# A change to a kernel

A Trainium2 kernel in Tile. Each change is traced through the code before it is run; then its result is given, and at the end why.

## The inputs

From the reference program:

~~~python
D_MODEL = 1024
BATCH = 1
SEQ = 256
DEPTH = 2
HEAD_DIM = 64
Q_BLOCK = 128
GLA_HEADS = 4
GLA_DK = 64
GLA_DV = 128
GLA_GATE_RANK = 16
GLA_GATE_TAU = 16.0
GLA_CHUNK = 64
DSA_HEADS = 8
IDX_HEADS = 8
IDX_DIM = 64
DSA_TOPK_MAX = 256
FOX_HEADS = 8
FORGET_BIAS_MEAN = 2.0
DIL_HEADS = 8
DIL_PATTERNS = ((128, 1), (512, 4), (2048, 16))
REL_BUCKETS = 32
REL_MAX_DIST = 2048
REL_HEADS = 8
D_FF = 2816
N_EXPERTS = 8
TOP_K = 2
D_FF_EXPERT = 3584
ALPHA = (2 * DEPTH) ** 0.25
BETA = (8 * DEPTH) ** -0.25
LN_EPS = 1e-5
AB_SPLITS = (GLA_HEADS * GLA_DK, GLA_HEADS * GLA_DK, GLA_HEADS * GLA_DV, GLA_HEADS * GLA_DV, GLA_GATE_RANK,
             DSA_HEADS * HEAD_DIM, DSA_HEADS * HEAD_DIM, DSA_HEADS * HEAD_DIM,
             IDX_HEADS * IDX_DIM, IDX_DIM, IDX_HEADS)
CD_SPLITS = (FOX_HEADS * HEAD_DIM, FOX_HEADS * HEAD_DIM, FOX_HEADS * HEAD_DIM, FOX_HEADS,
             DIL_HEADS * HEAD_DIM, DIL_HEADS * HEAD_DIM, DIL_HEADS * HEAD_DIM)
W_AB = sum(AB_SPLITS)
def setup_inputs(seed=0):
    out = dict(first_inputs(seed))
    for name, value in second_inputs(seed + 1).items():
        if name != "x":
            out[name + "_2"] = value
    return out
def setup_inputs(seed=0):
    import zlib
    import numpy as np
    out = dict(_drawn_inputs(seed))
    spreads = {}
    factors = {'b_gate_a': 4.054,
     'g_norm_a': 8.0,
     'b_forget': 33.664,
     'mix_norm_g_2': 5.167,
     'conv_b_2': 9.813,
     'conv_ln_g_2': 18.81,
     'conv_ln_b_2': 19.562,
     'ffn_norm_g_2': 3.972,
     'final_norm_g_2': 7.738}
    for name, (base, spread) in spreads.items():
        noise = np.random.default_rng([zlib.crc32(name.encode()), seed]).standard_normal(out[name].shape)
        drawn = base * np.exp(spread * noise) if base else spread * noise
        out[name] = jnp.asarray(drawn.astype(out[name].dtype))
    for name, factor in factors.items():
        out[name] = (out[name] * factor).astype(out[name].dtype)
    return out
~~~

## The kernel

This version passes the check below. Parts that the changes do not touch are left out, as marked.

~~~python
import math
from contextlib import ExitStack
import numpy as np
import concourse.bass as bass
import concourse.tile as tile
from concourse import mybir
from concourse._compat import with_exitstack
F32 = mybir.dt.float32
F32R = mybir.dt.float32r
BF16 = mybir.dt.bfloat16
I32 = mybir.dt.int32
U32 = mybir.dt.uint32
# ... lines 13 to 15 left out
P = 128
# ... lines 17 to 27 left out
class Buffers:
    def __init__(self):
        self.pools = []
    def add(self, pool, tag, n, until, since=0):
        self.pools.append((pool, tag, n, until, [(since, -1)] * n))
    def pick(self, i, done):
# ... lines 34 to 36 left out
        pool, tag, _, _, used = min(free, key=lambda p: p[4][-p[2]][0])
        used.append((i, i))
        return pool, tag
class Stream:
# ... lines 41 to 51 left out
        self.after = ()
        self.load_after = None
        self.before = {}
# ... lines 55 to 69 left out
    def _split(self, pool):
# ... lines 71 to 73 left out
        wh = pool.tile([P, 2048], F32R, tag="wh", name="wh")
        wl = pool.tile([P, 2048], F32R, tag="wl", name="wl")
# ... lines 76 to 82 left out
    def resume(self, after=(), n=None):
        self.after = after
# ... lines 85 to 88 left out
    def take(self):
        if self.first:
            with self.tc.high_priority():
                self._fill()
        else:
            self._fill()
        self.n_used += 1
        return self.ready.pop(0)
# ... lines 97 to 114 left out
def tile_model(ctx, tc, io, out):
# ... lines 116 to 118 left out
    rawp = ctx.enter_context(tc.tile_pool(name="rawp", bufs=R_RAW))
    wp = ctx.enter_context(tc.tile_pool(name="wp", bufs=N_SPLIT))
# ... lines 121 to 147 left out
    ws = Stream(tc, rawp, wp, order, native=[second + i for i in NATIVE2])
# ... lines 149 to 155 left out
    def mmt(name="mm"):
        return bank("mm", name)
    def mm(o, l, r, start, stop):
        return nc.tensor.matmul(o, l, r, start=start, stop=stop, skip_group_check=True)
    def mm3(o, lh, ll, rh, rl, start, stop):
        mm(o, lh, rh, start, False)
        mm(o, lh, rl, False, False)
        return mm(o, ll, rh, False, stop)
    def split_to(oh, ol, src):
        high = nc.scalar.activation(oh, src, AF.Copy)
        return high, nc.vector.tensor_tensor(ol, src, oh.bitcast(F32), op=ALU.subtract)
    def tok(tt):
        return slice(tt * P, (tt + 1) * P)
    def half(nh):
        return slice(nh * 512, (nh + 1) * 512)
    pows = []
    def load_small(t, ap):
        with tc.issue_after(pows[-1].ins) if pows else ExitStack():
            nc.gpsimd.dma_start(t, ap)
    def load_const(pool, name):
        ap = io[name]
        t = pool.tile(list(ap.shape), F32, tag=name, name=name, bufs=1)
        load_small(t, ap)
        return t
    def bcast(pool, ap, name):
        t = pool.tile([P, D], F32, tag=name, name=name, bufs=1)
        load_small(t, ap.partition_broadcast(P))
        return t
    def times32(t):
        nc.gpsimd.tensor_scalar(t, t, 32.0, None, op0=ALU.mult)
        return t
    def ln_params(pool, gi):
        return bcast(pool, io["ln_g"][gi], "lng"), bcast(pool, io["ln_b"][gi], "lnb")
    def transpose_tile(src, group, use):
        for kk in range(2):
            pt = bank(group, "ptr")
            for j in range(4):
                nc.tensor.transpose(pt[:, tok(j)], src[:, tok(kk * 4 + j)], ident)
            done = use(kk, pt.rearrange("p (j t) -> p j t", j=4))
        return done
    def parts_of(xT, tt, full=None):
        def split(kk, v):
            ks = slice(kk * 4, kk * 4 + 4)
            return split_to(xT[0][:, ks, tok(tt)], xT[1][:, ks, tok(tt)], v)
        vs = []
        def copy_first(kk, v):
            vs.append(v)
            nc.scalar.activation(full[:, kk * 4:kk * 4 + 4, tok(tt)], v, AF.Copy)
            if kk == 1:
# ... lines 205 to 215 left out
    def take8():
        return [w if w is None else w.rearrange("p (k n) -> p k n", k=8) for w in ws.take()]
    def take2():
        return [w.rearrange("p (k n) -> p k n", k=2) for w in ws.take()]
    def proj_cols(xT, full=None, group="mm"):
        wh, wl = take8()
        o = bank(group, "pc")
        for ct in range(2):
            for k in range(8):
                oc = o[:, ct * 256:(ct + 1) * 256]
                if wl is None:
                    mm(oc, wh[:, k, tok(ct)], full[:, k, :], k == 0, k == 7)
                else:
                    mm3(oc, wh[:, k, tok(ct)], wl[:, k, tok(ct)], xT[0][:, k, :], xT[1][:, k, :], k == 0, k == 7)
        return o.rearrange("p (c t) -> p c t", c=2)
    def proj_native(parts, full, n):
        for _ in range(n):
            def part(tt, w=take8()[0], o=mmt("pc")):
                for ct in range(2):
                    for k in range(8):
                        last = mm(o[:, ct * 256 + tt * P:ct * 256 + (tt + 1) * P], w[:, k, tok(ct)], full[:, k, tok(tt)],
                                  k == 0, k == 7)
                return last, o.rearrange("p (c t) -> p c t", c=2)
            parts.append(part)
    def proj_tok(xT, n=1, group="mm"):
        w_ = [take8() for _ in range(n)]
        o_ = [bank(group, "pt") for _ in range(n)]
        for tt in range(2):
            for (wh, wl), o in zip(w_, o_):
                for k in range(8):
                    mm3(o[:, tt * 256:(tt + 1) * 256], xT[0][:, k, tok(tt)], xT[1][:, k, tok(tt)],
# ... lines 247 to 252 stand in the diff
            for i, (a, b) in enumerate(((0, 0), (0, 1), (1, 1), (1, 0))):
                mm(o[:8, :T], w[a][:, k, :], xT[b][:, k, :], k == 0 and i == 0, k == 7 and i == 3)
        s_ = pool.tile([8, T], F32, tag="psm", name="psm", bufs=1)
        nc.vector.tensor_copy(s_, o[:8, :T])
        def turn():
            r = mmt(name)[:, :16].rearrange("p (t h) -> p t h", t=2)
            for tt in range(2):
                nc.tensor.transpose(r[:, tt, :], s_[:, tok(tt)], ident[:8, :8])
            return r
        return turn
    def out_mms(acc, oT, w, k0, tt, first, last):
        for nh in range(2):
            for kk in range(2):
                mm3(acc[nh], oT[0][:, k0 + kk, tok(tt)], oT[1][:, k0 + kk, tok(tt)],
                    w[0][:, kk, half(nh)], w[1][:, kk, half(nh)], first and kk == 0, last and kk == 1)
    def new_acc(t):
        return [bank("acc%d" % t, "acc%d" % nh) for nh in range(2)]
    def rstd_of(var, eps, scale=1.0, n=1, parts=None):
        v = sp.tile([P, n], F32, tag="rs_a%d" % n, name="rs_a")
        if parts is not None:
            t = sp.tile([P, 1], F32, tag="rs_v", name="rs_v")
            nc.gpsimd.tensor_scalar(t, parts[:, 0:1], eps / scale, None, op0=ALU.add)
            nc.gpsimd.tensor_tensor(v, parts[:, 1:2], t, op=ALU.add)
        else:
            nc.gpsimd.tensor_scalar(v, var, scale, eps, op0=ALU.mult, op1=ALU.add)
# ... lines 278 to 280 left out
    def residual_ln(pool, x, acc, params, xn, tt, use, n_r=2):
        with tc.high_priority():
            return _residual_ln(pool, x, acc, params, xn, tt, use, n_r)
    def _residual_ln(pool, x, acc, params, xn, tt, use, n_r):
# ... lines 285 to 287 left out
        for nh in range(2):
            nc.vector.scalar_tensor_tensor(r[:, half(nh)], x[:, tt, half(nh)], ALPHA, acc[nh],
                                           op0=ALU.mult, op1=ALU.add, accum_out=s2[:, nh:nh + 1])
        nmu = sp.tile([P, 1], F32, tag="nmu", name="nmu")
        nc.vector.scalar_tensor_tensor(nmu, s2[:, 0:1], s2[:, 1:2], mrow, op0=ALU.add, op1=ALU.mult)
# ... lines 293 to 295 left out
        for nh in range(2):
            c = half(nh)
            nc.vector.scalar_tensor_tensor(r[:, c], r[:, c], nmu, g[:, c], op0=ALU.add, op1=ALU.mult)
            done = nc.vector.scalar_tensor_tensor(xn[:, tt, c], r[:, c], rs, b[:, c], op0=ALU.mult, op1=ALU.add)
# ... lines 300 to 302 left out
    def rms_tile(h, g, o):
# ... lines 304 to 306 left out
        rs = rstd_of(None, 1e-6, 1.0 / D, parts=ss)
        for nh in range(2):
            c = half(nh)
            nc.vector.scalar_tensor_tensor(o[:, c], h[:, c], rs, g[:, c], op0=ALU.mult, op1=ALU.mult)
    def ffn(fp, fr, fw, xT, n, finish):
        accs = [new_acc(0), new_acc(1)]
        ws.more(3 * n, (fr, "wraw", 4), late=True)
        ws.wider(3 * n, fw, 1, True)
        ws.first = False
        def gate(shape, h1, h3):
            s1 = fp.tile(shape, F32, tag="s1", name="s1")
            nc.scalar.activation(s1, h1, AF.Silu)
            a = fp.tile(shape, F32, tag="a", name="a")
            nc.vector.tensor_tensor(a, s1, h3, op=ALU.mult)
            return a
        def parts(a):
            ah = fp.tile([P, 2, T], F32R, tag="ah", name="ah")
            al = fp.tile([P, 2, T], F32R, tag="al", name="al")
            split_to(ah, al, a)
            return ah, al
        a = gate([P, 2, 256], *proj_tok(xT, 2))
        for j in range(1, n):
            h1 = proj_cols(xT)
            if j == 1:
                pt = mmt("pa")
                for ft in range(2):
                    for tt in range(2):
                        nc.tensor.transpose(pt[:, tok(ft * 2 + tt)], a[:, tt, tok(ft)], ident)
                aT = parts(pt.rearrange("p (f t) -> p f t", f=2))
            nxt = parts(gate([P, 2, T], h1, proj_cols(xT)))
# ... lines 337 to 342 left out
        for tt in range(2):
# ... lines 344 to 361 left out
    def attention(mk, mkT, qT, kT, v, strip, extra, oT, k0, lg="lg", on_act=False):
        zs = {}
        def scores(tt, q):
# ... lines 365 to 376 left out
            for j in range(2):
# ... lines 378 to 382 left out
                for i in range(2):
                    h = (2 * q + i) * 2 + j
                    nc.vector.tensor_tensor_reduce(z[:, i, :S], lgs[j][:, i, :S], strip(h)[:, 256 - S:], 1.0, -3e38,
                                                   op0=ALU.add, op1=ALU.max, accum_out=mx[:, i:i + 1])
                nc.vector.tensor_scalar(nm, mx, -1.0, None, op0=ALU.mult)
# ... lines 388 to 391 left out
                for i in range(2):
                    if on_act:
                        nc.scalar.activation(z[:, i, :S], z[:, i, :S], AF.Copy, scale=rs[:, i:i + 1])
                    else:
                        nc.vector.tensor_scalar(z[:, i, :S], z[:, i, :S], rs[:, i:i + 1], None, op0=ALU.mult)
                zs[tt, q].append(z)
        def values(tt, q):
            pTs = []
            for z in zs.pop((tt, q)):
                pt = bank("ppt", "ppt")
                for i in range(2):
                    for st in range(tt + 1):
                        nc.tensor.transpose(pt[:, tok(i * (tt + 1) + st)], z[:, i, tok(st)], ident)
                pT = mkT([P, 4 * P], "pT")
                n = 2 * (tt + 1) * P
                nc.scalar.activation(pT[:, :n], pt[:, :n], AF.Copy)
                pTs.append(pT)
            po = bank("po", "po")[:, :T].rearrange("p (i t) -> p i t", i=2)
            for i in range(2):
                for st in range(tt + 1):
                    for j in range(2):
                        h = (2 * q + i) * 2 + j
                        mm(po[j * 64:(j + 1) * 64, i, :], v[:, st, h * 64:(h + 1) * 64],
                           pTs[j][:, tok(i * (tt + 1) + st)], st == 0, st == tt)
            c = slice(k0 + 2 * q, k0 + 2 * q + 2)
            split_to(oT[0][:, c, tok(tt)], oT[1][:, c, tok(tt)], po)
        return scores, values
    STEPS = ((0, 0), (0, 1), (1, 0), (1, 1))
    class Mix:
        def __init__(self, oT, finish):
            self.oT, self.finish = oT, finish
            self.w, self.acc = [], [None, None]
        def part(self, tt, i):
# ... lines 425 to 428 left out
            out_mms(self.acc[tt], self.oT, self.w[i], 2 * i, tt, i == 0, i == 3)
            if i == 3:
                self.finish(tt, self.acc[tt])
    def neg_log_sigmoid(mk, o, xin, shape):
        ab, e, u, c = [mk(shape, "ls" + n) for n in ("ab", "e", "u", "c")]
        nc.scalar.activation(ab, xin, AF.Abs)
        nc.scalar.activation(c, xin, AF.Copy)
        nc.scalar.activation(e, ab, AF.Exp, scale=-1.0)
        nc.vector.tensor_tensor(ab, ab, c, op=ALU.subtract)
        nc.vector.tensor_scalar(u, e, 1.0, None, op0=ALU.add)
        nc.vector.tensor_scalar(c, u, -1.0, None, op0=ALU.add)
        nc.vector.tensor_tensor(e, e, c, op=ALU.subtract)
        nc.scalar.activation(u, u, AF.Ln)
        nc.scalar.activation(c, u, AF.Exp, scale=-1.0)
        nc.vector.tensor_scalar(ab, ab, 0.5, None, op0=ALU.mult)
        nc.vector.tensor_tensor(e, e, c, op=ALU.mult)
        nc.vector.tensor_tensor(u, u, ab, op=ALU.add)
        nc.vector.tensor_tensor(o, u, e, op=ALU.add)
    x = xp.tile([P, 2, D], F32, tag="b8", name="x0")
    ident = cp.tile([P, P], F32, tag="ident", name="ident")
    with tc.high_priority():
        nc.sync.dma_start(ident, io["c_ident"])
        for tt in range(2):
            ws.load_after = nc.sync.dma_start(x[:, tt], io["x"][tok(tt), :])
# ... lines 453 to 456 left out
    xT = new_xT()
    for tt in range(2):
        transpose_tile(x[:, tt], "mm", parts_of(xT, tt))
    tabs = load_const(cp, "tabs")
    cs = load_const(cp, "c_causal")
    nident = cp.tile([P, P], BF16, tag="nident", name="nident")
    nc.vector.tensor_scalar(nident, ident, NEG, None, op0=ALU.mult)
    with tc.tile_pool(name="l0", bufs=1) as lp:
        def t2(shape, name):
            return lp.tile(shape, F32, tag="t2", name=name, bufs=4)
        oT = new_oT()
        c01 = load_const(lp, "c_c01")
        sel = lp.tile([P, 2, 256], BF16, tag="sel", name="sel")
        qT = lp.tile([P, 4, T], F32, tag="qT", name="qT")
        kT = lp.tile([P, 4, T], F32, tag="kT", name="kT")
        vb = lp.tile([P, 2, 512], F32, tag="vb", name="vb")
        with tc.tile_pool(name="gla", bufs=1) as gp:
# ... lines 474 to 480 stand in the diff
            oh = t2([33, 384], "oh")
            nc.gpsimd.dma_start(oh, io["c_oh"][:, 0, :])
            ws.first = True
            misc = proj_cols(xT)
            kiT = gp.tile([P, T], F32, tag="kiT", name="kiT")
            nc.scalar.activation(kiT, misc[:, 0, :], AF.Copy)
            gw = gp.tile([P, T], F32, tag="gw", name="gw")
            nc.gpsimd.memset(gw[0:32, :], 1.0)
            nc.vector.tensor_copy(gw[0:16, :], misc[0:16, 1, :])
            nc.vector.tensor_copy(gw[32:40, :], misc[32:40, 1, :])
            qiT = gp.tile([P, 4, T], F32, tag="qiT", name="qiT")
            for i in range(2):
                o = proj_cols(xT)
                nc.scalar.activation(qiT[:, 2 * i:2 * i + 2, :], o, AF.Copy)
            wi = gp.tile([P, 2, 8], F32, tag="wi", name="wi")
            pw = mmt("pw")
            for tt in range(2):
                nc.tensor.transpose(pw[:, tt * 8:(tt + 1) * 8], gw[32:40, tok(tt)], ident[32:40, 32:40])
# ... lines 499 to 501 left out
            for tt in range(2):
                S = P * (tt + 1)
                sc = gp.tile([P, 256], F32, tag="sc", name="sc", bufs=2)
                first = True
                for q in range(2):
                    pis = [bank("acc", "pi").rearrange("p (i s) -> p i s", i=2) for _ in range(2)]
                    for i in range(2):
                        for j in range(2):
                            r = slice(j * 64, j * 64 + 64)
                            mm(pis[j][:, i, :S], qiT[r, 2 * q + i, tok(tt)], kiT[r, :S], True, True)
                    for j in range(2):
                        rl = g2([P, 2, 256], "rl")
                        nc.scalar.activation(rl[:, :, :S], pis[j][:, :, :S], AF.Relu)
                        for i in range(2):
                            h = (2 * q + i) * 2 + j
                            nc.vector.scalar_tensor_tensor(sc[:, :S], rl[:, i, :S], wi[:, tt, h:h + 1],
                                                           cs[:, 256 - S:] if first else sc[:, :S],
                                                           op0=ALU.mult, op1=ALU.add)
                            first = False
                for r in range(8):
                    m8 = sp.tile([P, 8], F32, tag="m8", name="m8")
                    nc.vector.max(m8, sc[:, :S])
                    nc.vector.match_replace(sc[:, :S], m8, sc[:, :S], -3e38)
                nc.vector.scalar_tensor_tensor(sel[:, tt, :S], sc[:, :S], -3e38, c01[:, 256 - S:],
                                               op0=ALU.not_equal, op1=ALU.max)
            pg = mmt("pg")
            for tt in range(2):
# ... lines 529 to 544 stand in the diff
            for tt in range(2):
                QK = gp.tile([P, 2, 7, P], F32, tag="QK", name="QK")
# ... lines 547 to 568 stand in the diff
                for lp2 in range(4):
                    pas = [bank("acc", "pA").rearrange("p (l a t) -> p l a t", l=2, a=2) for _ in range(2)]
                    for l in range(2):
                        lv = lp2 * 2 + l
                        for pr in range(2):
                            for j in range(2):
                                r = slice(j * 64, j * 64 + 64)
                                if lv < 7:
                                    mm(pas[j][:, l, pr, :], QK[r, pr, lv, :], QK[r, pr, lv, :], True, True)
                                else:
                                    mm(pas[j][:, l, pr, :], kaT[r, pr, tok(tt)], qaT[r, pr, tok(tt)], True, True)
                    for j in range(2):
                        for l in range(2):
                            nc.vector.copy_predicated(at[:, 2 * j:2 * j + 2, :],
                                                      cM[:, lp2 * 2 + l, None, :].to_broadcast([P, 2, P]).bitcast(U32),
                                                      pas[j][:, l])
                AT.append(at)
            for i in range(2):
                nc.scalar.activation(qT[:, 2 * i:2 * i + 2, :], proj_cols(xT), AF.Copy, scale=0.125)
            cross = g2([P, 4, P], "cross")
            pxs = [mmt("pX")[:, :T].rearrange("p (a t) -> p a t", a=2) for _ in range(2)]
            for pr in range(2):
                for j in range(2):
                    r = slice(j * 64, j * 64 + 64)
                    mm(pxs[j][:, pr, :], xl[0][r, pr, :], xl[1][r, pr, :], True, True)
            for j in range(2):
                nc.vector.tensor_copy(cross[:, 2 * j:2 * j + 2, :], pxs[j])
            for tt in range(2):
                po = bank("acc", "pog")
                for h in range(4):
                    a = 2 * (h % 2) + h // 2
                    mm(po[:, tok(h)], AT[tt][:, a, :], va[:, tt, tok(h)], True, tt == 0)
                    if tt == 1:
                        mm(po[:, tok(h)], cross[:, a, :], va[:, 0, tok(h)], False, True)
                ss = sp.tile([P, 4], F32, tag="ssg", name="ssg")
                o_s = g2([P, 4, P], "o_s")
                sq = g2([P, P], "sq")
                nc.scalar.activation(o_s, po.rearrange("p (h v) -> p h v", h=4), AF.Copy)
# ... lines 607 to 609 left out
                for h in range(4):
                    nc.vector.scalar_tensor_tensor(o_s[:, h, :], o_s[:, h, :], rs[:, h:h + 1], sg[:, tt, tok(h)],
                                                   op0=ALU.mult, op1=ALU.mult)
                pt = mmt("pgt")
                for h in range(4):
                    nc.tensor.transpose(pt[:, tok(h)], o_s[:, h, :], ident)
                split_to(oT[0][:, 0:4, tok(tt)], oT[1][:, 0:4, tok(tt)], pt.rearrange("p (h t) -> p h t", h=4))
            for i in range(2):
                nc.scalar.activation(kT[:, 2 * i:2 * i + 2, :], proj_cols(xT), AF.Copy)
        with tc.tile_pool(name="t0", bufs=1) as tp, tc.tile_pool(name="t0w", bufs=2) as wo:
            lnp = ln_params(tp, 0)
            oh = tp.tile([33, 2, 384], F32, tag="oh", name="oh")
            nc.gpsimd.dma_start(oh, io["c_oh"][:, 1:3, :])
            ws.wider(6, wo, 2)
            xn = xp.tile([P, 2, D], F32, tag="b8", name="xn")
            xT2 = new_xT()
            scores, values = attention(t2, lambda sh, n: tp.tile(sh, F32, tag=n, name=n, bufs=2), qT, kT, vb,
                                       lambda h: strip[:, h, :], lambda h, tt: (nident, sel[:, tt, :P * (tt + 1)]), oT, 4)
            mix = Mix(oT, lambda tt, acc: residual_ln(tp, x, acc, lnp, xn, tt, parts_of(xT2, tt), 1))
            for i in range(2):
                scores(0, i)
                nc.scalar.activation(vb[:, :, i * 256:(i + 1) * 256], proj_tok(xT, group="pj"), AF.Copy)
# ... lines 632 to 637 left out
            ws.first = False
# ... lines 639 to 644 left out
            xT = xT2
            x = xn
            rows += [make_rows(t2, oh[:, i, :], i, i + 1) for i in range(2)]
    with tc.tile_pool(name="f0", bufs=2) as fp, tc.tile_pool(name="f0r", bufs=4) as fr, tc.tile_pool(name="f0w", bufs=1) as fw:
# ... lines 649 to 653 left out
        for e in range(NE):
            load_small(xg_d[e * 256:(e + 1) * 256].rearrange("(p t) (h c) -> p (t h) c", p=P, h=2),
                                zero[:, None, :].to_broadcast([P, 4, 512]))
        load_small(yg_d[ZROW:ZROW + 1].rearrange("o (h c) -> o h c", h=2), zero[0:1, None, :].to_broadcast([1, 2, 512]))
        xn = xp.tile([P, 2, D], F32, tag="b8", name="xn")
        xT2 = new_xT()
        ffn(fp, fr, fw, xT, NF, lambda tt, acc: residual_ln(fp, x, acc, lnp, xn, tt, parts_of(xT2, tt)))
        x, xT = xn, xT2
    def choose(tt, pr):
# ... lines 663 to 666 left out
        nc.vector.tensor_copy(lgt, pr)
# ... lines 668 to 675 left out
        nc.vector.tensor_scalar(off, sel[:, tt, :], -1e4, 1e4, op0=ALU.mult, op1=ALU.add)
        nc.vector.tensor_tensor(pos[:, tt, :], pq, off, op=ALU.add)
        nc.vector.tensor_scalar(nm, m8[:, 0:1], -1.0, None, op0=ALU.mult)
        nc.scalar.activation(ex, lgt, AF.Exp, bias=nm, scale=1.0)
        nc.vector.tensor_tensor(ex, ex, sel[:, tt, :], op=ALU.mult)
        nc.vector.tensor_reduce(dn, ex, axis=AX.X, op=ALU.add)
        nc.vector.reciprocal(rd, dn)
        nc.vector.tensor_scalar(comb[:, tt, :], ex, rd, None, op0=ALU.mult)
    def rows_of(tt):
        wk, bad = [sp.tile([P, 8], F32, tag="r8" + n, name=n) for n in ("rwk", "bad")]
        m8 = sp.tile([P, 8], F32, tag="r8rm", name="rm8")
        nc.vector.tensor_tensor(wk, eoff, pos[:, tt, :], op=ALU.subtract)
        nc.vector.max(m8, wk)
        nc.vector.tensor_scalar(ri[:, tt, :], m8[:, 0:2], -1.0, None, op0=ALU.mult)
        nc.vector.tensor_scalar(bad, pos[:, tt, :], float(P), -2e4, op0=ALU.is_ge, op1=ALU.mult)
        nc.vector.scalar_tensor_tensor(wk, eoff, 0.5, pos[:, tt, :], op0=ALU.mult, op1=ALU.subtract)
        nc.vector.tensor_tensor(wk, wk, bad, op=ALU.add)
        nc.vector.tensor_scalar(wk[:, NE - 1:NE], wk[:, NE - 1:NE], -2e4, None, op0=ALU.add)
        nc.vector.max(m8, wk)
        nc.vector.tensor_scalar(rg[:, tt, :], m8[:, 0:2], -1.0, float(ZROW), op0=ALU.mult, op1=ALU.min)
        for k in range(2):
            nc.vector.scalar_tensor_tensor(bad, wk, m8[:, k:k + 1], comb[:, tt, :], op0=ALU.is_equal, op1=ALU.mult,
# ... lines 698 to 700 left out
    wrr = load_const(mp, "w_r")
    tri = mp.tile([P, 2, P], BF16, tag="tri", name="tri")
    iota = load_const(mp, "c_iota")
# ... lines 704 to 706 left out
    ri = mp.tile([P, 2, 2], I32, tag="ri", name="ri")
    rg = mp.tile([P, 2, 2], I32, tag="rg", name="rg")
    gk = mp.tile([P, 2, 2], F32, tag="gk", name="gk")
    eoff = mp.tile([P, 8], F32, tag="eoff", name="eoff")
    for e in range(NE):
        nc.gpsimd.memset(eoff[:, e:e + 1], -256.0 * e)
    mr0 = spans.enter_context(tc.tile_pool(name="mr0", bufs=2))
    ws.more(16 + NW, (mr0, "wraw", 2))
    with tc.tile_pool(name="l1", bufs=1) as lp:
        def t2(shape, name):
            return lp.tile(shape, F32, tag="t2", name=name, bufs=6)
        strip = load_strip(lp, rows[1])
        oT = new_oT()
        ws.first = True
        with tc.tile_pool(name="fox", bufs=1) as gp:
# ... lines 722 to 757 stand in the diff
            qT2 = lp.tile([P, 4, T], F32, tag="qT", name="qT2")
            kT2 = lp.tile([P, 4, T], F32, tag="kT", name="kT2")
# ... lines 760 to 769 stand in the diff
            next(steps)
            cols(qT, 1, 0.125)
            cols(kT, 0, 1.0)
# ... lines 773 to 779 stand in the diff
                scores(*step)
                more[i]()
                if i:
                    values(*STEPS[i - 1])
            values(*STEPS[3])
        with tc.tile_pool(name="t1", bufs=1) as tp, tc.tile_pool(name="t1w", bufs=1) as wo:
            lnp = ln_params(tp, 2)
            ws.wider(4, wo, 1)
            xn = xp.tile([P, 2, D], F32, tag="b8", name="xn")
            scores, values = attention(t2, t2, qT2, kT2, v2, lambda h: strip[:, h, :], None, oT, 4)
            copied, logits, xTf = [], [], []
            def router(tt):
                pr = bank("ppt", "pr")[:, :8]
                def use(kk, v):
                    if tt == 0:
                        t = t2([P, 4, P], "xTf")
                    else:
                        if kk == 0:
                            xTf.append(tp.tile([P, 8, P], F32, tag="r", name="xTf", bufs=1))
                        t = xTf[0][:, kk * 4:kk * 4 + 4, :]
                    copied.append(nc.scalar.activation(t, v, AF.Copy))
                    for j in range(4):
                        mm(pr, t[:, j, :], wrr[:, kk * 4 + j, :], kk == 0 and j == 0, kk == 1 and j == 3)
                    if kk == 1 and tt == 0:
                        choose(0, pr)
                    elif kk == 1:
                        logits.append(pr)
# ... lines 807 to 812 left out
            mix = Mix(oT, finish)
            ws.more(4 + NW, (xp, "b8", 2))
# ... lines 815 to 821 left out
            ws.first = False
# ... lines 823 to 830 left out
    with tc.tile_pool(name="moer", bufs=4) as mr, tc.tile_pool(name="moe2", bufs=2) as m2:
        ws.first = False
        ws.more(NW, (mr, "wraw", 4))
        ws.more(NW, (xp, "b8", 1), late=True)
# ... lines 835 to 837 left out
        for tt in range(2):
            with tc.issue_after((copied[-1] if tt else normed[-2]).ins):
                nc.scalar.activation(xh[:, tt], x[:, tt], AF.Copy)
                nc.scalar.activation(y[:, tt], x[:, tt], AF.Copy, scale=ALPHA)
            with tc.issue_after(normed[-1].ins):
                done = nc.vector.tensor_tensor(xl_[:, tt], x[:, tt], xh[:, tt].bitcast(F32), op=ALU.subtract)
        with tc.high_priority(), tc.issue_after(done.ins):
            choose(1, logits[0])
        def sent(e, base):
            Pm = m2.tile([P, 2, P], F32R, tag="Pm", name="Pm", bufs=1)
            for tt in range(2):
                with tc.issue_after(done.ins) if e + base == 0 else ExitStack():
                    nc.vector.tensor_scalar(Pm[:, tt, :], iota, float(base), pos[:, tt, e:e + 1],
                                            op0=ALU.add, op1=ALU.is_equal)
# ... lines 852 to 856 left out
        def gather(e, base, xg=None):
            if xg is None:
                Pm = sent(e, base)
                xg = m2.tile([P, 2, 512], F32, tag="oel", name="xg", bufs=1)
                for nh in range(2):
                    pgx = mmt("pgx")
# ... lines 863 to 865 left out
                    nc.scalar.activation(xg[:, nh], pgx, AF.Copy)
            eT = (m2.tile([P, 8, P], F32R, tag="eTh", name="eTh"), m2.tile([P, 8, P], F32R, tag="eTl", name="eTl"))
            for nh in range(2):
                pgt = mmt("pgt")
                for j in range(4):
                    nc.tensor.transpose(pgt[:, tok(j)], xg[:, nh, tok(j)], ident)
# ... lines 872 to 887 left out
        def collect():
# ... lines 889 to 893 left out
            def add(tt):
# ... lines 895 to 898 left out
        def scatter(e, PT, acc):
# ... lines 900 to 903 left out
            def add(hint=False):
# ... lines 905 to 931 left out
        def experts(st, base):
            collected = []
            eTs, accs_, adds, PTs = {0: gather(0, base, fetch(0, base) if base else None)}, {}, [], {}
            def down(e, j, aT, hint=False):
                if j == 0:
                    accs_[e] = new_acc(e % 2)
                for b in range(2):
                    wh, wl = [w.rearrange("p (k n) -> p k n", k=2) for w in st.take()]
# ... lines 940 to 956 left out
            def up(eT, name):
                h = mmt(name)
                for kh in range(2):
                    wh, wl = [w.rearrange("p (k n) -> p k n", k=4) for w in st.take()]
# ... lines 961 to 964 left out
            def turn(a):
                pt = mmt("mpt")
# ... lines 967 to 1007 left out
        ws.after, ws.limit = normed[-2:], second
# ... lines 1009 to 1017 left out
        ws.before[second] = load_lnp
# ... lines 1019 to 1025 left out
        xT = new_xT()
        xTf = xp.tile([P, 8, T], F32, tag="b8", name="xTf")
        g, b, mixg = lnp[0][:, 0], lnp[0][:, 1], lnp[1]
        us, parts, first = [], [], []
# ... lines 1030 to 1068 left out
    with tc.tile_pool(name="s1", bufs=1) as lp:
# ... lines 1070 to 1078 left out
        oT = new_oT()
# ... lines 1080 to 1082 left out
        ws.first = True
# ... lines 1084 to 1091 left out
        for i in range(2):
            nc.scalar.activation(kT[:, 2 * i:2 * i + 2, :], proj_cols(xT, xTf), AF.Copy)
        v = lp.tile([P, 2, 512], F32, tag="v", name="v")
        scores, values = attention(t2, t2, qT, kT, v, lambda h: strip[:, h, :], None, oT, 0, on_act=True)
        def conv(ct):
            nc.scalar.activation(cv[:, ct, :], ug[:, ct, :], AF.Identity, bias=cpar[:, 0, ct:ct + 1],
                                 scale=cw[:, ct, 30:31])
            for j in range(30):
                back = 30 - j
                nc.vector.scalar_tensor_tensor(cv[:, ct, back:], ug[:, ct, :T - back], cw[:, ct, j:j + 1],
                                               cv[:, ct, back:], op0=ALU.mult, op1=ALU.add)
        for i, step in enumerate(STEPS):
            conv(i)
            scores(*step)
            if i < 2:
                nc.scalar.activation(v[:, :, i * 256:(i + 1) * 256], proj_tok(xT, group="pj"), AF.Copy)
            if i:
                values(*STEPS[i - 1])
        with tc.tile_pool(name="t2", bufs=1) as tp, tc.tile_pool(name="t2w", bufs=1) as wo:
            ffng = times32(bcast(tp, io["ffn_g"], "ffng"))
            ws.wider(4, wo, 1)
            xn = xp.tile([P, 2, D], F32, tag="b8", name="h1")
            xT = new_xT()
            def finish(tt, acc):
                for nh in range(2):
                    nc.vector.tensor_tensor(xn[:, tt, half(nh)], x[:, tt, half(nh)], acc[nh], op=ALU.add)
                u = tp.tile([P, D], F32, tag="u", name="u", bufs=2)
                rms_tile(xn[:, tt], ffng, u)
                transpose_tile(u, "acc%d" % tt, parts_of(xT, tt))
            mix = Mix(oT, finish)
# ... lines 1122 to 1124 left out
            nc.vector.tensor_tensor(cv, cv, pmu[:, None, :T].to_broadcast([P, 4, T]), op=ALU.subtract)
# ... lines 1126 to 1129 left out
            for tt in range(2):
                for ct in range(4):
                    mm(pvr[:, tt:tt + 1], ga[:, ct, tok(tt)], c512[:, 0:1], ct == 0, ct == 3)
# ... lines 1133 to 1138 left out
            for tt in range(2):
                nc.vector.tensor_scalar(dg[:, tt, :], ident, rs[:, tt:tt + 1], None, op0=ALU.mult)
                mm(prs[:, tok(tt)], ones, dg[:, tt, :], True, True)
            nc.vector.tensor_tensor(cv, cv, prs[:, None, :T].to_broadcast([P, 4, T]), op=ALU.mult)
            for ct in range(4):
                nc.scalar.activation(cv[:, ct, :], cv[:, ct, :], AF.Silu, bias=cpar[:, 2, ct:ct + 1],
                                     scale=cpar[:, 1, ct:ct + 1])
                split_to(oT[0][:, 4 + ct, :], oT[1][:, 4 + ct, :], cv[:, ct, :])
            ws.first = False
# ... lines 1148 to 1150 left out
    with tc.tile_pool(name="f2", bufs=2) as fp, tc.tile_pool(name="f2r", bufs=4) as fr, tc.tile_pool(name="f2w", bufs=1) as fw:
        fing = times32(bcast(fp, io["fin_g"], "fing"))
        o = xp.tile([P, 2, D], F32, tag="b8", name="o")
        def last(tt, acc):
            r = fp.tile([P, D], F32, tag="r", name="r")
            for nh in range(2):
                nc.vector.tensor_tensor(r[:, half(nh)], x[:, tt, half(nh)], acc[nh], op=ALU.add)
            rms_tile(r, fing, o[:, tt])
            for nh in range(2):
                (nc.sync, nc.scalar)[nh].dma_start(out[tok(tt), half(nh)], o[:, tt, half(nh)])
        ffn(fp, fr, fw, xT, NF, last)
def _buckets(max_dist, dist):
    f = np.float32
    d = np.maximum(dist, 1).astype(f)
    large = 16 + (np.log(d / f(16)) / f(math.log(max_dist / 16)) * f(16)).astype(np.int32)
    large = np.minimum(large, 31)
    return np.where(dist < 16, np.maximum(dist, 0), large)
def _constants():
    f = np.float32
    i = np.arange(P)
    c = {"c_ident": np.eye(P, dtype=f)}
    s = np.arange(256)
    nonc = s[None, :] > 128 + i[:, None]
    c["c_causal"] = np.where(nonc, f(NEG), f(0)).astype(f)
    c["c_c01"] = nonc.astype(f)
    E = np.zeros((P, 9, P), f)
    M = np.zeros((P, 8, P), f)
    t = i[None, :]
    u = i[:, None]
    for lv in range(7):
        h = 64 >> lv
        mid = (t // (2 * h)) * 2 * h + h
# ... lines 1183 to 1190 stand in the diff
    dist = 255 - np.arange(384)
    ohs = np.zeros((33, 3, 384), f)
    for n, md in ((0, 2048), (1, 2048), (2, 128)):
        b = _buckets(md, np.maximum(dist, 0))
        ohs[b, n, np.arange(384)] = 1
    m = (dist <= 128).astype(int) + (dist % 4 == 0) + (dist % 16 == 0)
    ohs[32, 1] = np.where((dist >= 0) & (m > 0), np.log(np.maximum(m, 1)), NEG).astype(f)
    ohs[32, 2] = np.where(dist >= 0, 0, NEG).astype(f)
    c["c_oh"] = ohs
    F = np.zeros((P, 384), f)
# ... lines 1201 to 1213 stand in the diff
    tri[:, 1] = 1
    c["c_tri"] = tri
    return c
# ... lines 1217 to 1222 stand in the diff
def _layout(i):
    i = {k: np.asarray(v) for k, v in i.items()}
    d = dict(_constants())
    d["x"] = i["x"][0]
    w = i["w_in_ab"][0]
    misc = np.zeros((1024, 256), np.float32)
    misc[:, 0:64] = w[:, 3600:3664]
# ... lines 1230 to 1243 stand in the diff
    d["w_r"] = np.ascontiguousarray(i["w_router"][0].reshape(8, P, 8).transpose(1, 0, 2))
    for n in (1, 3):
        w = i["w%d_moe" % n][0]
        d["w%d_m" % n] = np.ascontiguousarray(w.reshape(8, 2, 4, P, 7, 512).transpose(0, 4, 1, 3, 2, 5)).reshape(8, 7, 2, P, 2048)
    w = i["w2_moe"][0]
    d["w2_m"] = np.ascontiguousarray(w.reshape(8, 14, 2, P, 1024).transpose(0, 1, 3, 2, 4)).reshape(8, 14, P, 2048)
    d["ln_g"] = i["ln_g"].reshape(4, 1024)
    d["ln_b"] = i["ln_b"].reshape(4, 1024)
    tabs = np.ones((33, 2, 8), np.float32)
    tabs[:32, 0] = i["rel_table"]
    tabs[:32, 1] = i["rel_bias_2"]
    d["tabs"] = tabs
    d["mix_g"], d["ffn_g"], d["fin_g"] = i["mix_norm_g_2"][0], i["ffn_norm_g_2"][0], i["final_norm_g_2"]
    w = i["w_in_2"][0]
    d["w_in2"] = _kn(np.concatenate([w[:, c:c + P] for ct in range(0, 512, P) for c in (2048 + ct, 1536 + ct)]
                                    + [w[:, 0:1536]], axis=1))
    d["conv_w"] = np.ascontiguousarray(i["conv_w_2"][0].reshape(31, 4, P).transpose(2, 1, 0))
    d["conv_p"] = np.ascontiguousarray(np.stack([i["conv_b_2"][0], i["conv_ln_g_2"][0], i["conv_ln_b_2"][0]])
                                       .reshape(3, 4, P).transpose(2, 0, 1))
    d["w_out2"] = _k2(i["w_out_2"][0])
    d["w1_2"], d["w3_2"], d["w2_2"] = _kn(i["w_gate_2"][0]), _kn(i["w_up_2"][0]), _k2(i["w_down_2"][0])
    return {k: np.ascontiguousarray(v) for k, v in d.items()}
def build(arrays):
    import concourse.bacc as _bacc
    nc = _bacc.Bacc("TRN2", target_bir_lowering=False, num_devices=1)
    io = {n: nc.dram_tensor("in_" + n + "_dram", a.shape, mybir.dt.from_np(a.dtype), kind="ExternalInput").ap()
          for n, a in arrays.items()}
    out = nc.dram_tensor("out_0_dram", (T, D), F32, kind="ExternalOutput").ap()
    with tile.TileContext(nc) as tc:
        tile_model(tc, io, out)
    return nc
def kernel(**inputs):
# ... lines 1276 to 1279 left out
    return r.results[0]["out_0_dram"].reshape(1, T, D)
~~~

## The check

Each version is built for the chip and then run in the instruction-level simulator with its race detector on. The run must end, and the outputs must be finite and agree with the reference within bounds. A version can fail by a data race, a semaphore race, a deadlock, NaN or inf, wrong values, a read of memory that it has not written, or a refusal by the build. The simulator fills memory that was never written with NaN and refuses most reads of bytes that still belong to an earlier tile. Tile gives a tile its slot at its first write; tiles of one tag take their slots in the order in which the code first writes them, while other ready work may be reordered; a deadlock over slots is found when the kernel is built.

## Change 1, to the kernel above

~~~diff
--- before.py
+++ after.py
@@ -247,6 +247,15 @@
                         wh[:, k, :], wl[:, k, :], k == 0, k == 7)
         o_ = [o.rearrange("p (c t) -> p c t", c=2) for o in o_]
         return o_ if n > 1 else o_[0]
+    def proj_wide(xT):
+        o_ = [mmt("pt") for _ in range(2)]
+        for kh in range(2):
+            wh, wl = [w.rearrange("p (k n) -> p k n", k=4) for w in ws.take()]
+            for tt in range(2):
+                for kk in range(4):
+                    k = kh * 4 + kk
+                    mm3(o_[tt], xT[0][:, k, tok(tt)], xT[1][:, k, tok(tt)], wh[:, kk, :], wl[:, kk, :], k == 0, k == 7)
+        return o_
     def proj_small(pool, xT, w, name):
         o = mmt("psm")
         for k in range(8):
@@ -474,7 +483,8 @@
             def g2(shape, name):
                 return gp.tile(shape, F32, tag="g2", name=name, bufs=4)
             wgate = load_const(gp, "w_gate")
-            cE = load_const(gp, "c_E")
+            cE = gp.tile([P, 9, P], F32R, tag="c_E", name="c_E")
+            load_small(cE, io["c_E"])
             cM = load_const(gp, "c_M")
             gnorm = gp.tile([P, P], F32, tag="gnorm", name="gnorm")
             nc.gpsimd.dma_start(gnorm, io["g_norm"].partition_broadcast(P))
@@ -529,16 +539,19 @@
                 mm(pg[:, tt * 256:(tt + 1) * 256], gw[0:17, tok(tt)], wgate, True, True)
             g = g2([P, 2, 256], "g")
             neg_log_sigmoid(t2, g.rearrange("p t c -> p (t c)"), pg, [P, 512])
+            gh = gp.tile([P, 2, 256], F32R, tag="g2", name="gh", bufs=4)
+            gl = gp.tile([P, 2, 256], F32R, tag="g2", name="gl", bufs=4)
+            split_to(gh, gl, g)
             qaT = g2([P, 2, T], "qaT")
             kaT = g2([P, 2, T], "kaT")
             nc.scalar.activation(qaT, proj_cols(xT), AF.Copy, scale=0.125)
             nc.scalar.activation(kaT, proj_cols(xT), AF.Copy)
             va = gp.tile([P, 2, 512], F32, tag="va", name="va")
-            for i in range(2):
-                nc.scalar.activation(va[:, :, i * 256:(i + 1) * 256], proj_tok(xT), AF.Copy)
+            for tt, o in enumerate(proj_wide(xT)):
+                nc.scalar.activation(va[:, tt, :], o, AF.Copy)
             sg = gp.tile([P, 2, 512], F32, tag="sg", name="sg")
-            for i in range(2):
-                nc.scalar.activation(sg[:, :, i * 256:(i + 1) * 256], proj_tok(xT), AF.Silu)
+            for tt, o in enumerate(proj_wide(xT)):
+                nc.scalar.activation(sg[:, tt, :], o, AF.Silu)
             sgv = sg.rearrange("p t (h v) -> p (t h) v", v=P)
             nc.gpsimd.tensor_tensor(sgv, sgv, gnorm[:, None, :].to_broadcast([P, 8, P]), op=ALU.mult)
             AT, xl = [], []
@@ -547,22 +560,19 @@
                 QX = gp.tile([P, 2, P], F32, tag="QX", name="QX", bufs=2)
                 E2 = gp.tile([P, 2, 8, P], F32, tag="E2", name="E2")
                 for pr in range(2):
-                    gt = g[:, tt, tok(pr)]
                     for hf in range(2):
                         pe = mmt("pe")
-                        if hf == 0:
-                            mm(pe, gt, cE[:, 0:4, :], True, True)
-                        else:
-                            mm(pe[:, :384], gt, cE[:, 4:7, :], True, True)
-                            mm(pe[:, 384:], gt, cE[:, 7 + tt, :], True, True)
+                        c = slice(5 - tt, 9 - tt) if hf else slice(0, 4)
+                        mm(pe, gh[:, tt, tok(pr)], cE[:, c, :], True, False)
+                        mm(pe, gl[:, tt, tok(pr)], cE[:, c, :], False, True)
                         nc.scalar.activation(E2[:, pr, hf * 4:(hf + 1) * 4, :], pe.rearrange("p (l t) -> p l t", l=4), AF.Exp)
                 for lv in range(7):
                     h = 64 >> lv
                     ev, ov, kv, qv = [t_.rearrange("p a (b two h) -> p a b two h", two=2, h=h)
-                                      for t_ in (E2[:, :, lv, :], QK[:, :, lv, :], kaT[:, :, tok(tt)], qaT[:, :, tok(tt)])]
+                                      for t_ in (E2[:, :, lv + (tt if lv > 3 else 0), :], QK[:, :, lv, :], kaT[:, :, tok(tt)], qaT[:, :, tok(tt)])]
                     nc.vector.tensor_tensor(ov[:, :, :, 0, :], ev[:, :, :, 0, :], kv[:, :, :, 0, :], op=ALU.mult)
                     nc.vector.tensor_tensor(ov[:, :, :, 1, :], ev[:, :, :, 1, :], qv[:, :, :, 1, :], op=ALU.mult)
-                nc.vector.tensor_tensor(QX, E2[:, :, 7, :], (kaT if tt == 0 else qaT)[:, :, tok(tt)], op=ALU.mult)
+                nc.vector.tensor_tensor(QX, E2[:, :, 4 if tt else 7, :], (kaT if tt == 0 else qaT)[:, :, tok(tt)], op=ALU.mult)
                 xl.append(QX)
                 at = t2([P, 4, P], "AT")
                 nc.gpsimd.memset(at, 0.0)
@@ -722,36 +732,40 @@
             cF = load_const(gp, "c_F")
             bf = gp.tile([P, 8], F32, tag="bf", name="bf")
             load_small(bf, io["b_forget"].partition_broadcast(P))
-            c16 = load_const(gp, "c_16")
+            c48 = load_const(gp, "c_48")
             trif = load_const(gp, "c_tri")
             nc.vector.tensor_copy(tri, trif)
             wfr = load_const(gp, "w_f")
             wfh = gp.tile([P, 8, 8], F32R, tag="wfh", name="wfh")
             wfl = gp.tile([P, 8, 8], F32R, tag="wfl", name="wfl")
             split_to(wfh, wfl, wfr)
-            R16 = gp.tile([16, 256], F32, tag="R16", name="R16")
-            L16 = gp.tile([16, 8, 256], F32, tag="L16", name="L16")
+            R = gp.tile([48, 256], F32R, tag="R", name="R")
+            L_ = gp.tile([48, 8, 256], F32R, tag="L_", name="L_")
             def forget():
                 turn = proj_small(gp, xT, (wfh, wfl), "pf")
                 yield
                 pf = turn()
                 fb = gp.tile([P, 2, 8], F32, tag="fb", name="fb")
                 nc.vector.tensor_tensor(fb, pf, bf[:, None, :].to_broadcast([P, 2, 8]), op=ALU.add)
-                L = gp.tile([P, 2, 2, 16], F32, tag="L", name="L")
+                L = gp.tile([P, 2, 2, 48], F32, tag="L", name="L")
                 nc.gpsimd.memset(L, 0.0)
                 neg_log_sigmoid(lambda sh, n: gp.tile(sh, F32, tag=n, name=n), L[:, :, 0, 0:8], fb, [P, 2, 8])
                 nc.vector.tensor_scalar(L[:, :, 1, 8:16], L[:, :, 0, 0:8], -1.0, None, op0=ALU.mult)
+                nc.vector.tensor_copy(L[:, :, :, 32:48], L[:, :, :, 0:16])
                 yield
                 for s in range(2):
                     pF = mmt("pF")
-                    mm(pF[:16, :256], L[:, 0, s, :], cF[:, 0:256], True, False)
-                    mm(pF[:16, 128:256], L[:, 1, s, :], cF[:, 0:128], False, True)
-                    if s == 0:
-                        nc.vector.tensor_scalar(R16, pF[:16, :256], c16[:, 0:1], None, op0=ALU.add)
-                    else:
-                        for h in range(8):
-                            nc.vector.tensor_scalar(L16[:, h, :], pF[:16, :256], c16[:, 1:2], c16[:, 2 + h:3 + h],
-                                                    op0=ALU.add, op1=ALU.mult)
+                    mm(pF[:48, :256], L[:, 0, s, :], cF[:, 0:256], True, False)
+                    mm(pF[:48, 128:256], L[:, 1, s, :], cF[:, 0:128], False, True)
+                    sums = gp.tile([48, 256], F32, tag="sums", name="sums", bufs=2)
+                    nc.vector.tensor_scalar(sums, pF[:48, :256], c48[:, s:s + 1], None, op0=ALU.add)
+                    parts = R if s == 0 else gp.tile([48, 256], F32R, tag="Lp", name="Lp")
+                    nc.scalar.activation(parts, sums, AF.Copy)
+                    low = slice(32, 48)
+                    nc.vector.scalar_tensor_tensor(parts[low], sums[low], c48[low, s:s + 1], parts[low].bitcast(F32),
+                                                   op0=ALU.add, op1=ALU.subtract)
+                for h in range(8):
+                    nc.vector.tensor_scalar(L_[:, h, :], parts.bitcast(F32), c48[:, 2 + h:3 + h], None, op0=ALU.mult)
             qT = gp.tile([P, 4, T], F32, tag="qT", name="qT")
             kT = gp.tile([P, 4, T], F32, tag="kT", name="kT")
             v = gp.tile([P, 2, 512], F32, tag="v", name="v")
@@ -760,10 +774,9 @@
             v2 = lp.tile([P, 2, 512], F32, tag="v", name="v2")
             def cols(t, i, scale, group="mm"):
                 nc.scalar.activation(t[:, 2 * i:2 * i + 2, :], proj_cols(xT, group=group), AF.Copy, scale=scale)
-            for i, o in enumerate(proj_tok(xT, 2)):
-                nc.scalar.activation(v[:, :, i * 256:(i + 1) * 256], o, AF.Copy)
-            for i, o in enumerate(proj_tok(xT, 2)):
-                nc.scalar.activation(v2[:, :, i * 256:(i + 1) * 256], o, AF.Copy)
+            for t in (v, v2):
+                for tt, o in enumerate(proj_wide(xT)):
+                    nc.scalar.activation(t[:, tt, :], o, AF.Copy)
             steps = forget()
             next(steps)
             cols(qT, 0, 0.125)
@@ -773,7 +786,7 @@
             next(steps, None)
             cols(kT, 1, 1.0)
             scores, values = attention(t2, t2, qT, kT, v, lambda h: cs,
-                                       lambda h, tt: (L16[:, h, tok(tt)], R16[:, :P * (tt + 1)]), oT, 0, "lg4")
+                                       lambda h, tt: (L_[:, h, tok(tt)], R[:, :P * (tt + 1)]), oT, 0, "lg4")
             more = [lambda: cols(qT2, 0, 0.125, "pj"), lambda: cols(qT2, 1, 0.125, "pj"),
                     lambda: cols(kT2, 0, 1.0, "pj"), lambda: cols(kT2, 1, 1.0, "pj")]
             for i, step in enumerate(STEPS):
@@ -1183,8 +1196,9 @@
         right = t >= mid
         E[:, lv] = np.where(right, (u >= mid) & (u <= t), (u > t) & (u < mid))
         M[:, lv] = ((u // (2 * h)) == (t // (2 * h))) & (u % (2 * h) < h) & (t % (2 * h) >= h)
-    E[:, 7] = u > t
-    E[:, 8] = u <= t
+    E[:, 5:8] = E[:, 4:7].copy()
+    E[:, 8] = u > t
+    E[:, 4] = u <= t
     M[:, 7] = u == t
     c["c_E"] = E * f(-1.0 / 16.0)
     c["c_M"] = M
@@ -1201,13 +1215,14 @@
     F[:, :128] = u <= t
     F[:, 128:] = 1
     c["c_F"] = F
-    c16 = np.zeros((16, 10), f)
-    c16[8:, 0] = 1
-    c16[:8, 1] = 1
-    for h in range(8):
-        c16[h, 2 + h] = 1
-        c16[8 + h, 2 + h] = 1
-    c["c_16"] = c16
+    c48 = np.zeros((48, 10), f)
+    for o in (0, 32):
+        c48[o + 8:o + 16, 0] = 1
+        c48[o:o + 8, 1] = 1
+        for h in range(8):
+            c48[o + h, 2 + h] = 1
+            c48[o + 8 + h, 2 + h] = 1
+    c["c_48"] = c48
     c["c_iota"] = np.broadcast_to(i.astype(f), (P, P)).copy()
     tri = np.zeros((P, 2, P), f)
     tri[:, 0] = u < t
@@ -1217,6 +1232,9 @@
 def _kn(w):
     n = w.shape[1] // 256
     return np.ascontiguousarray(w.reshape(8, P, n, 256).transpose(2, 1, 0, 3)).reshape(n, P, 2048)
+def _k4(w):
+    n = w.shape[1] // 512
+    return np.ascontiguousarray(w.reshape(2, 4, P, n, 512).transpose(3, 0, 2, 1, 4)).reshape(2 * n, P, 2048)
 def _k2(w):
     n = w.shape[0] // 256
     return np.ascontiguousarray(w.reshape(n, 2, P, 1024).transpose(0, 2, 1, 3)).reshape(n, P, 2048)
@@ -1230,14 +1248,15 @@
     misc[:, 64:128] = w[:, 3600:3664]
     misc[:, 128:144] = w[:, 1536:1552]
     misc[:, 160:168] = w[:, 3664:3672]
-    d["w_ab"] = _kn(np.concatenate([misc, w[:, 3088:3600], w[:, 0:512], w[:, 512:1024], w[:, 1024:1536],
-                                    w[:, 1552:2064], w[:, 2064:2576], w[:, 2576:3088]], axis=1))
+    d["w_ab"] = np.concatenate([_kn(np.concatenate([misc, w[:, 3088:3600], w[:, 0:512]], axis=1)), _k4(w[:, 512:1536]),
+                                _kn(w[:, 1552:3088])])
     d["w_out_ab"] = _k2(i["w_out_ab"][0])
     d["w_gate"] = np.concatenate([i["w_gate_a"][0], i["b_gate_a"][0][None]], axis=0)
     d["g_norm"] = i["g_norm_a"][0]
     d["w1_d"], d["w3_d"], d["w2_d"] = _kn(i["w1_dense"][0]), _kn(i["w3_dense"][0]), _k2(i["w2_dense"][0])
     w = i["w_in_cd"][0]
-    d["w_cd"] = _kn(np.concatenate([w[:, 1024:1536], w[:, 2568:3080], w[:, 0:1024], w[:, 1544:2568]], axis=1))
+    d["w_cd"] = np.concatenate([_k4(np.concatenate([w[:, 1024:1536], w[:, 2568:3080]], axis=1)),
+                                _kn(np.concatenate([w[:, 0:1024], w[:, 1544:2568]], axis=1))])
     d["w_f"] = np.ascontiguousarray(w[:, 1536:1544].reshape(8, P, 8).transpose(1, 0, 2))
     d["b_forget"] = i["b_forget"][0]
     d["w_out_cd"] = _k2(i["w_out_cd"][0])
~~~

### Trace

1. The hunks, in order.
- `proj_wide`: two "mm" banks, two `ws.take()`, outputs 512 wide.
- `cE` becomes F32R, loaded by `load_small`.
- `gh`, `gl` join tag "g2" (`bufs=4`); `va` and `sg` come from `proj_wide`.
- The decay matmuls read `gh`, `gl` and a reordered `cE`; the `E2` indices shift for tt=1.
- `forget`: 48 partitions, with `R`, `L_`, `sums`, `Lp`, `c48`.
- `v` and `v2` come from `proj_wide`.
- `extra` reads `L_` and `R`.
- The `c_E` columns are reordered.
- `c_48` replaces `c_16`.
- `_k4` is added.
- `w_ab` and `w_cd` are laid out anew.

2. Tag "g2" has four slots. The first writes in code order, before the change, were: `rl` ×8 (released after the `sc` updates), `g`, `qaT`, `kaT`, `cross`, then `o_s`, `sq` per tt. `g` was read by the `pe` matmuls through tt=1, so `g`, `qaT`, `kaT` were live together, and `g` was gone before `o_s` and `sq`.

After the change the order is `g`, `gh`, `gl`, `qaT`, `kaT`, `cross`, `o_s`, `sq`. Is there a point where five tiles must live at once?
- `g` is written by the last line of `neg_log_sigmoid`: slot count 1.
- `split_to(gh, gl, g)`: ScalarE writes `gh` (2), VectorE writes `gl` from `g` and `gh` (3).
- `gt = g[:, tt, tok(pr)]` is removed, so the subtract is the last printed reader of `g`. `g` is released: 2 live.
- `qaT` takes a slot (3), and `kaT` takes one once `g` is released (4). The subtract needs neither `qaT` nor `kaT`, so no cycle forms.
- `gh`, `gl`, `qaT`, `kaT` fill all four slots through the tt loop. Inside that loop the tiles are `QK`, `QX`, `E2` (own tags) and `at` (tag "t2"). None uses "g2".
- `gh` and `gl` are last read by the `pe` matmuls at tt=1, pr=1, hf=1. `qaT` and `kaT` are last read by the lv=7 matmul at tt=1.
- `cross` is first written by `tensor_copy(cross[...], pxs[j])`. `pxs` needs `xl[1]`, which already follows the tt=1 `pe` matmuls. The release of `gh` does not depend on `cross`.
- `pxs` holds two "mm" banks until `cross` has a slot. The `pe` tiles come earlier in code order among "mm" writes, so they are not blocked behind `pxs`.
- `cross`, `o_s`, `sq` plus the next `o_s` make four, with `gh`, `gl` and the others gone.

The peak is four, equal to `bufs`. All these tiles are 2048 bytes per partition, so the slot size is unchanged.

3. The `cE` load. The source `c_E` is float32 and the destination float32r. The Trainium skill, DMA: Bandwidth & Descriptors, states that a float32r destination always counts as a cast and that casts are issued from GpSimd only. `load_small` calls `nc.gpsimd.dma_start`, which meets that. The values are 0 and −1/16, a power of two that rounding leaves exact.

4. `cE` columns. After `E[:, 5:8] = E[:, 4:7].copy()`: columns 0–3 are lv0–3, column 4 is `u <= t`, columns 5–7 are lv4–6, column 8 is `u > t`.
- hf=0: `slice(0, 4)` gives `E2` 0–3 = lv0–3.
- tt=0, hf=1: `slice(5, 9)` gives `E2` 4,5,6 = lv4–6 and `E2` 7 = `u > t`. The reader uses `lv + 0` and `QX` reads 7, the old `cE[:, 7 + 0]`.
- tt=1, hf=1: `slice(4, 8)` gives `E2` 4 = `u <= t` and `E2` 5–7 = lv4–6. The reader uses `lv + 1` for lv>3, and `QX` reads 4, the old `cE[:, 8]`.

All indices match. Each `pe` is one group of 512 columns: `True, False` then `False, True`, over M=128. Both operands are F32R, and the sum is (gh+gl)·E.

5. `proj_wide` against `_k4`. For 1024 columns n=2. The row index is kh·512+kk·128+p; the transpose yields (block, kh, p, kk, col), reshaped to 4 chunks of 2048. Take `kh` viewed as `k=4` gives `[P, 4, 512]`, and k = 4·kh+kk picks the matching `xT` chunk. Each `o_[tt]` is its own bank, started at k=0 and stopped at k=7. The two groups interleave across kh but never share a bank.

Take counts: `w_ab` was 14 chunks (256+512·6.5 counted as 256+6·512+256 would be wrong, so in full: misc 256 plus seven blocks of 512 = 3840 columns = 15 chunks). New: (256+512+512)/256 = 5, `_k4` 4, (3088−1552)/256 = 6, total 15. The order is misc, qi, qa/ka, `va` (512:1024), `sg` (1024:1536), then 1552:3088 as before. `w_cd` was 3072 columns = 12; new 4 + 2048/256 = 12, with `v` then `v2` first. Two "mm" banks at once were already taken by `proj_tok(xT, 2)`, so the group holds two.

6. `forget`, values. `L` is zeroed by the memset, then columns 32:48 copy 0:16; columns 16:32 stay zero. Call the cumulative sum C.
- s=0: `pF` rows 0–7 and 32–39 hold C; `c48[:, 0]` adds 1 on rows 8–15 and 40–47. `parts` = hi(`sums`). On rows 32–47: (sums + c) − parts. Rows 32–39 give C − hi(C) = lo. Rows 40–47 give (1+1) − 1 = 1.
- s=1: rows 8–15 and 40–47 hold −C; rows 0–7 and 32–39 hold 1. Low rows 32–39 give 1; rows 40–47 give lo(−C).
- `L_[:, h]` keeps rows h, 8+h, 32+h, 40+h. The contraction is 1·hi(C_s) + hi(−C_t)·1 + 1·lo(C_s) + lo(−C_t)·1 = C_s − C_t, the old quantity. Rows 16–31 are zero on both sides and are written by the 48-row instructions, so no NaN enters.

After the loop `parts` names `Lp`, the s=1 tile, as the h loop needs.

7. `forget`, legality and banks. The first matmul has M=48 with start, covering quadrants 0 and 1. The Trainium skill, PSUM — Partial Sum Buffer, states that the first matmul clears the bits on the quadrants it writes and sets them on its columns; the second matmul, on columns 128:256 of the same 48 partitions, therefore accumulates. In the `scalar_tensor_tensor`, both tensor inputs, the pointer scalar and the output start at partition 32. The Trainium skill, VectorE: DVE Perf Modes, states that differing start partitions are what the compiler refuses; here they agree. The write is in place on `parts[low]`, and Tile orders it after the ScalarE copy. VectorE already writes F32R outputs in `split_to`. The matmul that consumes `extra` lies in lines left out; it receives two F32R operands with K=48.

8. Space. In "gla" nothing grows. In "fox": `L` grows from 256 to 768 bytes, `sums` adds 2×1024, `Lp` 1024; `R` and `L_` keep 1024 and 8192 per partition. Growth is about 3.5 KiB; the total cannot be formed from the printed lines.

9. Weighing. No fault follows from the printed lines. The riskiest access is the first write of `kaT`, which needs the fourth "g2" slot; it is closed by `split_to(gh, gl, g)` being the last reader of `g`. Remaining doubts are the SBUF margin in "fox" and the rounding of large C into hi and lo, which the low rows restore. The version is expected to pass.

Verdict before the run: it passes the check (chance of passing: 80 in 100).

### Result

The version failed with a data race.

~~~text
PsumBankConflict: PSUM bank conflict (core 0): PE WRITE(lg_3997) and the earlier PE WRITE(lg_3997) both use PSUM bank 5, partitions 0-31, and nothing orders them: the earlier instruction is PE instruction #2643 and engine PE is only synchronized with PE instructions through #2593. PSUM collision: two Tensor Engine matmuls from different row tiles (stationary operands at SBUF partitions 64 and 0, tiling mode 64x128) write the same PSUM bank quadrant (partitions 0-127 and 0-127) without ordering. The PE array runs different row tiles of one tiling mode concurrently; on trn2 this is NRT error 1004 (PSUM_COLLISION) at 4 or more fp32 columns per matmul and silently wrong sums at 1-2 columns.
Prior Instruction I-3999 :  PE Matmult out=[dt.float32@lg_3997_set:[[512, 128], [1, 128]]] in=[dt.float32@kT_3551_set+65536:[[1024, 64], [1, 128]], dt.float32@qT_3550_set+65536:[[1024, 64], [1, 128]]] start_tensor_calc=True stop_tensor_calc=False tile_size=(64, 128) tile_position=(64, 0) 
Current Instruction I-4001 :  PE Matmult wait:S[DVE_49]>=337 out=[dt.float32@lg_3997_set:[[512, 128], [1, 128]]] in=[dt.float32r@R_3548_set:[[256, 48], [1, 128]], dt.float32r@L__3549_set+256:[[2048, 48], [1, 128]]] start_tensor_calc=False stop_tensor_calc=True tile_size=(64, 128) tile_position=(0, 0) 
~~~

## Trying a fix

The message names two TensorE writes to `lg_3997`, bank 5. I-3999 multiplies `kT` and `qT`, 64 rows from partition 64 (+65536 over a row of 1024), tile position (64, 0). I-4001 multiplies `R` and `L_`, 48 rows from partition 0, position (0, 0), and closes the group. Both have tile size (64, 128), so queue order does not keep them apart. The change set this off: `R16` and `L16` had 16 rows, likely a 32-row tile of another mode; 48 rows round up to 64. A repair must move the product out of 64-row mode. Splitting it into 16-row products at 0 and 32 would set two row tiles of one mode against each other. Low parts at partitions 64 to 79 give 80 rows, hence one full 128-row tile. Other printed products that share a bank show no such pair.

~~~diff
--- before.py
+++ after.py
@@ -740,6 +740,6 @@
             wfl = gp.tile([P, 8, 8], F32R, tag="wfl", name="wfl")
             split_to(wfh, wfl, wfr)
-            R = gp.tile([48, 256], F32R, tag="R", name="R")
-            L_ = gp.tile([48, 8, 256], F32R, tag="L_", name="L_")
+            R = gp.tile([80, 256], F32R, tag="R", name="R")
+            L_ = gp.tile([80, 8, 256], F32R, tag="L_", name="L_")
             def forget():
                 turn = proj_small(gp, xT, (wfh, wfl), "pf")
@@ -748,19 +748,19 @@
                 fb = gp.tile([P, 2, 8], F32, tag="fb", name="fb")
                 nc.vector.tensor_tensor(fb, pf, bf[:, None, :].to_broadcast([P, 2, 8]), op=ALU.add)
-                L = gp.tile([P, 2, 2, 48], F32, tag="L", name="L")
+                L = gp.tile([P, 2, 2, 80], F32, tag="L", name="L")
                 nc.gpsimd.memset(L, 0.0)
                 neg_log_sigmoid(lambda sh, n: gp.tile(sh, F32, tag=n, name=n), L[:, :, 0, 0:8], fb, [P, 2, 8])
                 nc.vector.tensor_scalar(L[:, :, 1, 8:16], L[:, :, 0, 0:8], -1.0, None, op0=ALU.mult)
-                nc.vector.tensor_copy(L[:, :, :, 32:48], L[:, :, :, 0:16])
+                nc.vector.tensor_copy(L[:, :, :, 64:80], L[:, :, :, 0:16])
                 yield
                 for s in range(2):
                     pF = mmt("pF")
-                    mm(pF[:48, :256], L[:, 0, s, :], cF[:, 0:256], True, False)
-                    mm(pF[:48, 128:256], L[:, 1, s, :], cF[:, 0:128], False, True)
-                    sums = gp.tile([48, 256], F32, tag="sums", name="sums", bufs=2)
-                    nc.vector.tensor_scalar(sums, pF[:48, :256], c48[:, s:s + 1], None, op0=ALU.add)
-                    parts = R if s == 0 else gp.tile([48, 256], F32R, tag="Lp", name="Lp")
+                    mm(pF[:80, :256], L[:, 0, s, :], cF[:, 0:256], True, False)
+                    mm(pF[:80, 128:256], L[:, 1, s, :], cF[:, 0:128], False, True)
+                    sums = gp.tile([80, 256], F32, tag="sums", name="sums", bufs=2)
+                    nc.vector.tensor_scalar(sums, pF[:80, :256], c48[:, s:s + 1], None, op0=ALU.add)
+                    parts = R if s == 0 else gp.tile([80, 256], F32R, tag="Lp", name="Lp")
                     nc.scalar.activation(parts, sums, AF.Copy)
-                    low = slice(32, 48)
+                    low = slice(64, 80)
                     nc.vector.scalar_tensor_tensor(parts[low], sums[low], c48[low, s:s + 1], parts[low].bitcast(F32),
                                                    op0=ALU.add, op1=ALU.subtract)
@@ -1216,6 +1216,6 @@
     F[:, 128:] = 1
     c["c_F"] = F
-    c48 = np.zeros((48, 10), f)
-    for o in (0, 32):
+    c48 = np.zeros((80, 10), f)
+    for o in (0, 64):
         c48[o + 8:o + 16, 0] = 1
         c48[o:o + 8, 1] = 1
~~~

With 80 rows the product should take tile size (128, 128), a different mode from the 64-row products, as layer 0's 128-row extra product already does. Rows 16 to 63 are zero through `L` and `c48`, so the sum is unchanged, and the low operands all start at partition 64. `L` grows from 768 to 1280 bytes per partition; the other tiles keep theirs. The small space cost and a fault hidden behind the first race are the remaining risks; passing is likely. Chance of passing: 87 in 100.

The patched version passed the check.

The run passed: with 80 rows the product no longer meets the 64-row tiles in one mode, and no fault that the race had hidden appeared. The patched version was not run on a chip. The patch cures the fault by changing the tiling mode; it adds no wait and keeps the high and low split. The passing run prints no tile size, so that 80 rows take the (128, 128) tile is inferred. The sentence "A repair must move the product out of 64-row mode" was too strict: a wait between the two products, or the same row position for both, would also keep the rule. The rows in `c_48` now number 80, so only its name is stale. What the cause says of the 16-row mode is a guess, marked "likely".

## Why change 1 failed

The deciding rule is on the PSUM page that step 7 cites: different row tiles of one tiling mode may not write the same bank quadrant at the same time, and software has to keep them apart. Before the change the same pair of products stood in the group, likely protected by the smaller mode of the 16-row operands; no run shown prints that mode.

A chip would be harmed: that page reports error 1004 from 4 fp32 columns, and these matmuls write 128.

The trace in hindsight. Step 7 stopped at the fault: "The matmul that consumes `extra` lies in lines left out; it receives two F32R operands with K=48." The score matmuls are left out, but the step never asked which row tile the move from K=16 to K=48 selects. The printed code gave the other party: `HEAD_DIM = 64`, `qT` and `kT` of shape `[P, 4, T]` for eight heads, `h = (2 * q + i) * 2 + j` with `lgs[j]`, so odd heads likely sit at partition 64 while `R` and `L_` start at 0. The PSUM page cited in that step carries the row-tile warning; only its accumulation rule was used.

Two slips changed nothing. Step 2 says all "g2" tiles are 2048 bytes; `sq` is `[P, P]`, 512 bytes. Step 5 opens with "14 chunks" for `w_ab`; 15 is right. The trace named no fault at all. Step 9 was false in calling the first write of `kaT` the riskiest access and in expecting a pass: the access that failed was the `extra` matmul. Its doubt over SBUF space in "fox" did not come true, even with the larger `L` of the patched version.

To carry over. When a change alters the contraction size or start partition of a matmul that writes a PSUM bank also written by another matmul with K below 128, work out the row-tile size and position of both. The same tiling mode at different row positions in one bank quadrant, with no wait or explicit drain between them, is a collision.
